# A change to a kernel

A Trainium2 kernel in raw Bass. Each change is traced through the code before it is run; then its result is given, and at the end why.

## The inputs

From the reference program:

~~~python
D_MODEL = 1024
BATCH = 1
SEQ = 128
DEPTH = 2
DEC_BATCH = 1
DEC_SEQ = 256
PAST_LEN = 128
GRID_W = 64
N_EVEN = (DEPTH + 1) // 2
N_ODD = DEPTH // 2
EPS = 1e-6
GN_EPS = 64e-5
ROPE_BASE = 10000.0
Q_BLOCK = 128
H_A = 4
DK_A = 64
DV_A = 128
ALPHA_RANK = 16
GATE_NORM = 16.0
CHUNK = 64
H_B = 8
N_B = 64
W_LORA = 64
A_LORA = 64
G_LORA = 128
H_C = 8
Q_RANK = 256
KV_RANK = 128
NOPE_C = 64
ROPE_C = 32
DV_C = 64
H_D = 4
DH_D = 64
DV_D = 128
N_EXPERTS = 16
N_GROUPS = 4
EXPERTS_PER_GROUP = N_EXPERTS // N_GROUPS
TOP_K = 2
D_FF_EXPERT = 512
MIX_WIDTH = H_A * DV_A + H_B * N_B
EVEN_SPLITS = (H_A * DK_A, H_A * DK_A, H_A * DV_A, H_A * DV_A, 2 * ALPHA_RANK,
               H_B * N_B, H_B * N_B, H_B * N_B, 2 * W_LORA, 2 * A_LORA, G_LORA)
ODD_SPLITS = (Q_RANK, KV_RANK, ROPE_C, H_D * 2 * DH_D, H_D * 2 * DH_D, H_D * DV_D)
EVEN_COLS = sum(EVEN_SPLITS)
ODD_COLS = sum(ODD_SPLITS)
kernel_name = 'hybrid_diffusion_prefix_trunk_step'
~~~

The reference program's inputs, by name, type and shape:

~~~text
x_prompt: float32 [1, 128, 1024]
x_sample: float32 [1, 256, 1024]
state_gla: float32 [1, 1, 2, 4, 64, 128]
state_rwkv: float32 [1, 1, 2, 8, 64, 64]
cache_mla_ckv: float32 [1, 1, 128, 128]
cache_mla_krope: float32 [1, 1, 128, 32]
cache_diff_k: float32 [1, 1, 4, 2, 128, 64]
cache_diff_v: float32 [1, 1, 4, 128, 128]
c: float32 [1, 1024]
c_ctx: float32 [1024]
norm_g: float32 [2, 2, 1024]
w_mod: float32 [2, 1024, 6144]
b_mod: float32 [2, 6144]
ev_w_in: float32 [1, 1024, 3488]
gla_a_up: float32 [1, 2, 16, 256]
gla_a_b: float32 [1, 2, 256]
gla_o_g: float32 [1, 128]
rw_w0: float32 [1, 2, 512]
rw_w2: float32 [1, 2, 64, 512]
rw_a0: float32 [1, 2, 512]
rw_a2: float32 [1, 2, 64, 512]
rw_g2: float32 [1, 128, 512]
rw_kk: float32 [1, 512]
rw_ka: float32 [1, 512]
rw_rk: float32 [1, 8, 64]
rw_gn_g: float32 [1, 512]
rw_gn_b: float32 [1, 512]
ev_w_out: float32 [1, 1024, 1024]
od_w_in: float32 [1, 1024, 1952]
mla_qa_g: float32 [1, 256]
mla_q_up: float32 [1, 256, 768]
mla_kva_g: float32 [1, 128]
mla_kv_up: float32 [1, 128, 1024]
mla_qn_g: float32 [1, 96]
mla_kn_g: float32 [1, 96]
diff_qn_g: float32 [1, 64]
diff_kn_g: float32 [1, 64]
diff_lam: float32 [1, 4, 64]
diff_subln_g: float32 [1, 128]
od_w_out: float32 [1, 1024, 1024]
moe_w_router: float32 [1024, 16]
moe_b_router: float32 [16]
moe_w_gate: float32 [2, 16, 1024, 512]
moe_w_up: float32 [2, 16, 1024, 512]
moe_w_down: float32 [2, 16, 512, 1024]
~~~

## The kernel

This version passes the check below. Parts that the changes do not touch are left out, as marked.

~~~python
import math
from contextlib import ExitStack
import concourse.bass as bass
from concourse import mybir
F32 = mybir.dt.float32
I32 = mybir.dt.int32
ALU = mybir.AluOpType
ACT = mybir.ActivationFunctionType
AX = mybir.AxisListType
P = 128
D = 1024
KD = D // P
TILES = 3
NTOK = TILES * P
# ... lines 15 to 17 left out
NE = 16
FF = 512
KF = FF // P
SLOTS = 3
# ... lines 22 to 42 left out
NX = (2 * NTOK - NE) // P
ROWS = (NE + NX) * P
# ... lines 45 to 62 left out
def bc(ap, axis, n):
    a = ap.unsqueeze(axis)
    shape = list(a.shape)
    shape[axis] = n
    return a.broadcast_to(shape)
def build(nc, io, known):
    seen = {}
    count = {"pe": 0, "act": 0, "dve": 0, "pool": 0}
    with ExitStack() as ctx:
# ... lines 72 to 74 left out
        def sem(name):
            if name not in sems:
                sems[name] = ctx.enter_context(nc.semaphore(name))
            return sems[name]
        for e in count:
            sem(e)
        def tick(engine, *name):
            count[engine] += 1
            if name:
                seen[name] = (engine, count[engine])
            return sem(engine), 1
        def when(*name):
            engine, value = known.get(name, ("pe", 1)) if known is not None else ("pe", 1)
            if known and name not in known:
                raise KeyError(name)
            return sem(engine), value
        def end(engine, stage):
            seen[("end", engine, stage)] = (engine, count[engine])
# ... lines 93 to 98 left out
        PB = ctx.enter_context(nc.psum_tensor("PB", [P, 8, 512], F32))
        cst = sb("cst", NCONST)
        cols = sb("cols", NCOL)
        x = sb("x", TILES * D)
        hT = sb("hT", KD * NTOK)
        ring = sb("ring", SLOTS * CHUNK)
        gate = sb("gate", 2 * 2 * D)
        modT = sb("modT", 2 * 96)
        mulA = sb("mulA", 4 * KD * 2)
        scT = sb("scT", 16)
        small = sb("small", 256)
        brout = sb("brout", 16)
        wrout = sb("wrout", KD * NE)
# ... lines 112 to 114 left out
        Xd = nc.dram_tensor("dispatched", (ROWS, D), F32, kind="Internal").ap()
        Yd = nc.dram_tensor("expert_out", (ROWS, D), F32, kind="Internal").ap()
        arena_words = 26704
        arena = sb("arena", arena_words)
        def C(name, lo=0, n=None):
            s, w = _C[name]
            return cst[:, s + lo:s + (w if n is None else lo + n)]
        xv = x[:, :].rearrange("p (t d) -> p t d", t=TILES)
        hTv = hT[:, :].rearrange("p (k n) -> p k n", k=KD)
# ... lines 124 to 129 stand in the diff
        def carve(at):
            pos = [at]
# ... lines 132 to 140 left out
        oG = take(2 * 512).rearrange("p (t n) -> p t n", t=2)
# ... lines 142 to 158 left out
        aup = take(512)
        w2 = take(512)
# ... lines 161 to 167 stand in the diff
        xn = tokm.rearrange("p (b c) n -> p b (c n)", b=2)
        take = carve(0)
# ... lines 170 to 191 left out
        xb = take(2 * D).rearrange("p (b d) -> p b d", b=2)
        xT = take(2 * D).rearrange("p (b n) -> p b n", b=2)
# ... lines 194 to 196 left out
        yb = take(2 * D).rearrange("p (b d) -> p b d", b=2)
# ... lines 198 to 200 left out
        yg = slots_x[:, 0:6 * D].rearrange("p (c d) -> p c d", c=6)
        assert 2 * D + 2 * FF == TILES * D
        htok = arena[:, 3 * CHUNK + 2 * D:3 * CHUNK + 2 * D + TILES * D].rearrange("p (t d) -> p t d", t=TILES)
# ... lines 204 to 206 left out
            a, w = _M[name]
            return cmoe[:, a:a + w]
# ... lines 209 to 220 stand in the diff
        stream += [("mix", MIX_OOUT + n, ("outp", 1, n)) for n in range(2)]
        where, landed = {}, {}
        cnt = [0] * SLOTS
        for i, (kind, src, name) in enumerate(stream):
            s = (i if i < first else i - first) % SLOTS
            cnt[s] += 1
            where[name], landed[name] = s, 16 * cnt[s]
        w_land = [sem(f"w_landed{s}") for s in range(SLOTS)]
# ... lines 229 to 240 left out
        half = NE // 2
        per = [sum(1 for n in stream[:first] if where[n[2]] == m) for m in range(SLOTS)]
        per1 = [sum(1 for n in stream[first:] if where[n[2]] == m) for m in range(SLOTS)]
        for n in stream[first:]:
            landed[n[2]] += 16 * half
# ... lines 246 to 250 left out
        for l in range(2):
            ring_base = [16 * (per[m] + l * (half + per1[m])) for m in range(SLOTS)]
            base_loop.append(loop(blk, l * NE, 2, [w_land, w_land1], [ring_base, [16 * half * l] * 3],
                                  (x_land, 16 * half * l), (y_st, 16 * half * l + 16)))
            ext = [sem(f"ext{l}_w_landed{m}") for m in range(3)]
# ... lines 256 to 261 stand in the diff
            owner = [None] * SLOTS
            def load(kind, src, name):
                s = where[name]
# ... lines 265 to 267 left out
                dram = io["w_mod"][src[0], src[1]] if kind == "mod" else io["w_mix"][src]
                sp.dma_start(ring[:, s * CHUNK:(s + 1) * CHUNK], dram).then_inc(w_land[s], 16)
# ... lines 270 to 274 left out
            def experts(l):
# ... lines 276 to 289 left out
                n_extra = nc.sync.value_load(xtab[0:1, 7:8], min_val=0, max_val=NX)
                with sp.If(n_extra > 0):
                    X = extra_loop[l]
                    sp.wait_ge(*steps_of(L, "gu", None, NE - 1))
                    sp.wait_ge(*steps_of(L, "dn", None, NE - 1))
                    with sp.Fori(0, NX) as i:
                        e = nc.sync.value_load(xtab[0:1, bass.ds(i, 1)], min_val=0, max_val=NE - 1)
                        weights(X, l, i, 0, 0, e)
                        sp.wait_ge(*steps_of(X, "xT_p", i, -1))
                        sp.dma_start(xb[:, 0, :], Xd[bass.ds(i * P + NE * P, P), :]).then_inc(X["rows"][0][0], 16)
                sp.wait_ge(*when("y_all", l))
            for item in stream[:first]:
                load(*item)
            experts(0)
            for item in stream[first:]:
# ... lines 305 to 307 left out
        def _(pool):
# ... lines 309 to 323 left out
            def late_rows(g):
                meet(pool, "pool", f"units{g}")
                dma(rowsG, io["rows_gain"].partition_broadcast(P), "ld_late")
# ... lines 327 to 335 stand in the diff
                        if v > 1:
                            pool.wait_ge(*when("t1", *w, v - 1))
# ... lines 338 to 348 stand in the diff
                for h in range(4):
                    r = 64 * (h % 2)
# ... lines 351 to 370 left out
            def experts(l):
                meet(pool, "pool", f"mixer{l}")
                dma(cmoe, io["consts_moe"], "ld_cmoe")
                pool.wait_ge(sem("xd_zero"), 32)
                pool.wait_ge(*when("rows", l))
                for t in range(TILES):
                    pool.wait_ge(*when("htok", l, t))
                    for ch in range(2):
                        pool.indirect_dma_start(
                            Xd, bass.IndirectOffsetOnAxis(ap=rows_i[:, 3 * ch + t:3 * ch + t + 1], axis=0),
# ... lines 381 to 383 left out
                with pool.Fori(0, half) as i:
                    for b in range(2):
                        pool.wait_ge(*steps_of(L, "xT_p", i, b - 2))
                        pool.dma_start(xb[:, b, :], Xd[bass.ds(i * 2 * P + b * P, P), :]).then_inc(x_land[b], 16)
                pool.wait_ge(*when("y_all", l))
                for t in range(TILES):
                    for ch in range(2):
                        pool.indirect_dma_start(
                            yg[:, 3 * ch + t, :], None, Yd,
# ... lines 393 to 420 left out
        def _(pe):
            reader = [None] * 8
            def claim(b, *name):
                if reader[b] is not None:
                    pe.wait_ge(*when(*reader[b]))
                reader[b] = name
            def mm(out, lhsT, rhs, start=True, stop=True, **k):
                return nc.tensor.matmul(out, lhsT, rhs, start=start, stop=stop, **k)
            def tp(out, in_, n=P):
                return nc.tensor.transpose(out, in_, ident[0:n, 0:n])
            def chunk_landed(*name):
                pe.wait_ge(w_land[where[name]], landed[name])
                return slot[where[name]]
            def mod_chunk(l, n, bank):
                w = chunk_landed("modp", l, n)
                claim(bank, "modT", l, n)
                for j in range(4):
                    for k in range(KD):
# ... lines 439 to 448 stand in the diff
                    claim(4 + n % 2, "gate", l, n)
                    mm(PB[:, 4 + n % 2, :], C("ones"), xn[:, 0, 512 * (n % 2):512 * (n % 2) + 512])\
# ... lines 451 to 460 left out
            def project(name, tiles, chunks, width):
                bank = 0
                for n in range(chunks):
                    w = chunk_landed(*name, n)
                    ncol = min(512, width - 512 * n)
                    for i, t in enumerate(tiles):
                        claim(bank % 4, *name, "evac", n, i)
                        for k in range(KD):
                            ins = mm(PB[:, bank % 4, 0:ncol], hTv[:, k, t * P:(t + 1) * P], w[:, k, 0:ncol],
                                     k == 0, k == KD - 1)
                        bank += 1
                        ins.then_inc(*tick("pe", *name, "p", n, i))
                    seen[(*name, n)] = ("pe", count["pe"])
# ... lines 474 to 479 left out
            def gla(g, w, combo):
                u = (g, w)
                for i, d in combo:
                    pe.wait_ge(*when("loT", g, i))
                claim(0, "ga_z", *u)
                for i, d in combo:
                    ins = mm(PB[:, 0, 256 * d:256 * d + 256], loT[0:32, i, 3, :], aup[0:32, 256 * d:256 * d + 256])
# ... lines 487 to 491 left out
                for i, d in combo:
                    inc, rest = (C("le"), C("gt")) if d == 0 else (C("ge"), C("lt"))
                    la = tmpE[0][:, 256 * d:256 * d + 256]
                    mm(PB[:, 1, 256 * d:256 * d + 256], inc, la)
                    mm(PB[:, 2, 256 * d:256 * d + 256], rest, la)
                    for j in range(2):
                        ins = mm(PB[:, 3, 4 * d + 2 * j:4 * d + 2 * j + 2], la[:, 128 * j:128 * j + 128], C("half"))
# ... lines 499 to 508 left out
                for d in range(2):
                    pe.wait_ge(*when("gqkT", *u, d))
                    for h in range(4):
                        r, j = 64 * (h % 2), h // 2
                        ins = mm(PB[:, 6 + h % 2, 256 * d + 128 * j:256 * d + 128 * j + 128],
# ... lines 514 to 516 left out
                for i, d in combo:
                    claim(d, "gout", *u, d)
                    for h in range(4):
                        mm(PB[:, d, 128 * h:128 * h + 128], G4[:, h, 128 * d:128 * d + 128],
                           E[:, i, EV + 128 * h:EV + 128 * h + 128], h == 0, False, skip_group_check=True)
                for n in range(2):
                    for i, d in combo:
# ... lines 524 to 526 left out
                        for j in range(2):
                            mm(PB[r:r + CH, d, 256 * j:256 * j + 256], TT[d][:, j, r:r + CH], SG[:, d, j, :],
                               False, n == 1, skip_group_check=True)
                        claim(2 + d, "gS", *u, d, n)
                        for j in range(2):
                            ins = mm(PB[:, 2 + d, 256 * j:256 * j + 256],
# ... lines 533 to 535 left out
            def rwkv(g, i, d):
                u = (g, i, d)
                inc, exc = (C("le"), C("lt")) if d == 0 else (C("ge"), C("gt"))
                r = 64 * d
                claim(d, "r_zw", *u)
                mm(PB[:, d, :], loT[r:r + 64, i, 0, :], w2[r:r + 64, :]).then_inc(*tick("pe", "zw", *u))
                claim(2 + d, "r_za", *u)
                mm(PB[:, 2 + d, :], loT[r:r + 64, i, 1, :], a2[r:r + 64, :]).then_inc(*tick("pe", "zr", *u))
# ... lines 544 to 546 left out
                mm(PB[:, 4, :], inc, lw)
                claim(5, "e_exc", *u)
                mm(PB[:, 5, :], exc, lw)
                claim(6, "e_wc", *u)
                for j in range(4):
                    ins = mm(PB[:, 6, 2 * j:2 * j + 2], lw[:, 128 * j:128 * j + 128], C("half"))
                ins.then_inc(*tick("pe", "rcum", *u))
# ... lines 554 to 559 stand in the diff
                    claim(p, "TT", *u, p)
                    f = (2 * hf + p) * 128
                    for a in range(4):
                        ins = tp(PB[:, p, 128 * a:128 * a + 128], tokm[:, a, f:f + 128])
                    ins.then_inc(*tick("pe", "tT", *u, p))
                for p in range(2):
                    pe.wait_ge(*when("TT", *u, p))
                    T = TT[p]
                    for b in range(2):
                        r = 64 * b
                        claim(2 + 2 * p + b, "G", *u, p)
                        for a in range(2):
                            ins = mm(PB[:, 2 + 2 * p + b, 256 * a:256 * a + 256], T[r:r + 64, 2 + a, :], T[r:r + 64, 0:2, :])
                    ins.then_inc(*tick("pe", "gram", *u, p))
                    for b in range(2):
                        r, bank = 64 * b, (6 if p == 0 else 0) + b
# ... lines 576 to 582 stand in the diff
                            pe.wait_ge(*when("XT0", *u, p))
                        else:
                            pe.wait_ge(*when("X", *u, p, v - 1))
                        pe.wait_ge(*when("LJ", *u, p, v))
                        claim(6 + p, "T1", *u, p, v)
                        for b in range(2):
                            h = 2 * p + b
                            ins = mm(PB[:, 6 + p, 128 * b:128 * b + 128], LJ4[:, h, :], X4[:, h, :])
                        ins.then_inc(*tick("pe", "t1", *u, p, v))
                    for p in range(2):
# ... lines 593 to 595 left out
                        if v < 5:
                            claim(6 + p, "X", *u, p, v)
                            for b in range(2):
                                h = 2 * p + b
                                ins = mm(PB[:, 6 + p, 256 + 128 * b:384 + 128 * b], XT4[:, h, :], T14[:, h, :])
                            ins.then_inc(*tick("pe", "dx", *u, p, v))
                        claim(p, "XT", *u, p, v)
                        for b in range(2):
# ... lines 604 to 611 stand in the diff
                        if n:
                            pe.wait_ge(*when("S", *u, p, 0))
                        claim(2 + p, "RH", *u, p, n)
                        for b in range(2):
                            h = 2 * p + b
                            V = E[:, i, EVB + (4 * hf + h) * 64:EVB + (4 * hf + h + 1) * 64]
                            mm(PB[r:r + CH, 2 + p, 64 * b:64 * b + 64], G4[:, h, 256 + r:256 + r + CH], V, b == 0, False,
                               skip_group_check=True)
                        mm(PB[r:r + CH, 2 + p, 0:128], TT[p][:, 0, r:r + CH], SR[:, d, 2 * hf + p, :], False, True,
                           skip_group_check=True).then_inc(*tick("pe", "rh", *u, p, n))
                    claim(4, "Y", *u, n)
                    for h in range(4):
                        V = E[:, i, EVB + (4 * hf + h) * 64:EVB + (4 * hf + h + 1) * 64]
                        mm(PB[r:r + CH, 4, 64 * h:64 * h + 64], G4[:, h, 384 + r:384 + r + CH], V, h == 0, False,
                           skip_group_check=True)
                    for p in range(2):
                        mm(PB[r:r + CH, 4, 128 * p:128 * p + 128], TT[p][:, 1, r:r + CH], SR[:, d, 2 * hf + p, :],
                           False, False, skip_group_check=True)
                    for p in range(2):
# ... lines 631 to 634 left out
                        for b in range(2):
                            h = 2 * p + b
                            ins = mm(PB[r:r + CH, p, 64 * b:64 * b + 64], XT4[:, h, r:r + CH], RH[:, 64 * h:64 * h + 64],
                                     skip_group_check=True)
                        ins.then_inc(*tick("pe", "uu", *u, p, n))
                    for p in range(2):
                        pe.wait_ge(*when("U", *u, p, n))
                        claim(6 + p, "S", *u, p, n)
                        f = (2 * hf + p) * 128
                        mm(PB[:, 6 + p, 0:128], tokm[r:r + CH, 2, f:f + 128], UU[r:r + CH, 128 * p:128 * p + 128],
                           True, False, skip_group_check=True)
                        mm(PB[:, 6 + p, 0:128], tokm[r:r + CH, 3, f:f + 128], E[r:r + CH, i, EVB + f:EVB + f + 128],
                           False, True, skip_group_check=True).then_inc(*tick("pe", "su", *u, p, n))
                    for h in range(4):
                        ins = mm(PB[r:r + CH, 4, 64 * h:64 * h + 64], G4[:, h, 128 + r:128 + r + CH],
# ... lines 650 to 658 left out
            def even_out(g, i, t):
                pe.wait_ge(sem("ld_late"), 32 * (g + 1))
                claim(5, "omix", g, i)
                mm(PB[:, 5, :], loT[:, i, 2, :], g2w).then_inc(*tick("pe", "gm", g, i))
                mixed_T(("omix", g, i), lambda k: (oG if k < 4 else yR)[:, i, 128 * (k % 4):128 * (k % 4) + 128], t, 0)
# ... lines 664 to 670 left out
            def router(l):
# ... lines 672 to 676 left out
                for t in range(TILES):
                    for k in range(KD):
                        ins = mm(PB[:, 0, 16 * t:16 * t + 16], hTv[:, k, t * P:(t + 1) * P],
                                 wrout[:, 16 * k:16 * k + 16], k == 0, k == KD - 1)
# ... lines 681 to 691 left out
                for t in range(TILES + 1):
                    for q in range(t):
                        ins = mm(PB[:, 1, 16 * t:16 * t + 16], M("ones"), mask[:, 16 * q:16 * q + 16], q == 0,
                                 t == TILES and q == t - 1)
                    if t < TILES:
                        mm(PB[:, 1, 16 * t:16 * t + 16], M("earlier"), mask[:, 16 * t:16 * t + 16], t == 0, True)
# ... lines 698 to 734 left out
            def experts(l):
# ... lines 736 to 755 left out
                with pe.If(n_extra > 0):
                    X = extra_loop[l]
                    for step in ("hT_v", "y_a", "y_v"):
                        pe.wait_ge(*steps_of(L, step, None, NE - 1))
# ... lines 760 to 765 left out
            def odd_keys_queries():
# ... lines 767 to 785 left out
                for kt in range(4):
                    pe.wait_ge(*when("cqT", [0, 3, 1, 2][kt]))
                    for b in range(2):
                        claim(2 + b, "k_raw", kt)
                        ins = mm(PB[:, 2 + b, :], ckT[:, kt, :], kvup[:, 512 * b:512 * b + 512])
# ... lines 791 to 810 left out
            def attend():
# ... lines 812 to 825 left out
                def scores(u):
                    q, kk, vs, n = operands(u)
                    claim(u % 2, "prob", u)
                    mm(PB[:, u % 2, 0:128 * n], q, kk).then_inc(*tick("pe", "sc", u))
# ... lines 830 to 836 left out
                def values(u):
# ... lines 838 to 841 left out
                    for k, v in enumerate(vs):
                        ins = mm(PB[:, 4 + u % 2, 0:w], probT[:, u % 2, k, :], v, k == 0, k == len(vs) - 1)
# ... lines 844 to 858 left out
            pe.wait_ge(*when("scT"))
            for n in range(EARLY_MODS):
                mod_chunk(0, n, n % 2)
            norm(0, 0)
            for g, tiles in enumerate(((0,), (1, 2))):
# ... lines 864 to 877 left out
                    lora_T(g, i)
                for w, combo in enumerate(COMBOS[g]):
# ... lines 880 to 887 stand in the diff
                for i, t in enumerate(tiles):
                    even_out(g, i, t)
                end("pe", f"out_g{g}")
            for l in range(2):
# ... lines 892 to 904 left out
                project(("outp", l), (0, 1, 2), 2, D)
# ... lines 906 to 911 left out
        def _(act):
            def step(ins, *name):
                ins.then_inc(*tick("act", *name))
                act.wait_ge(sem("act"), count["act"])
# ... lines 916 to 942 left out
            def gla(g, w):
# ... lines 944 to 948 left out
                fn(t1, t1, ACT.Ln, "ln", *u, bias=1.0)
# ... lines 950 to 957 left out
            def rwkv(g, i, d):
# ... lines 959 to 968 left out
                for hf in range(2):
                    w = (g, i, d, hf)
                    act.wait_ge(*when("tT", *w, 0))
                    if hf:
# ... lines 973 to 1000 left out
            def store(L, i, c, b, row):
# ... lines 1002 to 1006 left out
                act.dma_start(Yd[row, :], yb[:, b, :]).then_inc(L["stores"][0][b], 16)
            def experts(l):
# ... lines 1009 to 1018 left out
                for n in (NE - 2, NE - 1):
                    store(L, None, n, n % 2, slice(n * P, (n + 1) * P))
                n_extra = nc.scalar.value_load(xtab[0:1, 7:8], min_val=0, max_val=NX)
                with act.If(n_extra > 0):
                    X = extra_loop[l]
                    for b in range(2):
                        act.wait_ge(*loads_of(L, y_st[b], L["stores"][1], None, NE - 2 + b))
                    with act.Fori(0, NX) as i:
                        rows_copy(X, i, 0, 0)
                        silu(X, i, 0, 0)
                        store(X, i, 0, 0, bass.ds(i * P + NE * P, P))
                    act.wait_ge(*loads_of(X, X["stores"][0][0], X["stores"][1], None, NX - 1))
                for b in range(2):
                    act.wait_ge(*loads_of(L, y_st[b], L["stores"][1], None, NE - 2 + b))
                fn(small[:, 254:255], small[:, 75:76], ACT.Copy, "y_all", l)
# ... lines 1034 to 1046 stand in the diff
                    fn(E[:, i, EGL:EGL + 128], E[:, i, EGL:EGL + 128], ACT.Sigmoid, "lora", g, i)
                    root("kk", g, i)
                for w, combo in enumerate(COMBOS[g]):
                    gla(g, w)
                    for i, d in combo:
# ... lines 1052 to 1056 left out
            for l in range(2):
# ... lines 1058 to 1089 left out
                for t in range(TILES):
# ... lines 1091 to 1094 left out
                    seen[("htok", l, t)] = ("act", count["act"])
# ... lines 1096 to 1099 left out
        def _(dve):
            V = nc.vector
            def step(ins, *name):
                ins.then_inc(*tick("dve", *name))
                dve.wait_ge(sem("dve"), count["dve"])
# ... lines 1105 to 1113 left out
            def red(out, a, *name, op=ALU.add):
                step(V.tensor_reduce(out, a, AX.X, op), *name)
            def rstd(n, scale, eps, *name):
                ts(small[:, 0:n], small[:, 0:n], scale, eps, ALU.mult, ALU.add, "var", *name)
# ... lines 1118 to 1120 left out
            def mod_chunk(l, n, bank):
                dve.wait_ge(*when("modp", l, n))
                tt(modTv[:, l, 4 * n:4 * n + 4, :], PB[:, bank, 0:8].rearrange("p (j c) -> p j c", c=2),
                   bc(cols[:, COL_BM + 48 * l + 4 * n:COL_BM + 48 * l + 4 * n + 4], 2, 2), ALU.add, "modT", l, n)
                for s in range(2):
                    if n == 6 * s + 3:
# ... lines 1127 to 1137 stand in the diff
                        dve.wait_ge(*when("spread", l, n - 2))
                    col = modTv[:, l, 24 * s + 16 + 4 * h:24 * s + 20 + 4 * h, c]
                    tt(xn[:, 0, 512 * h:512 * h + 512].rearrange("p (j n) -> p j n", j=4), bc(ident, 1, 4), bc(col, 2, P),
# ... lines 1141 to 1144 left out
            def gate_copy(l, n):
                s, c, h = n // 4, n // 2 % 2, n % 2
                dve.wait_ge(*when("spread", l, n))
                cp(gatev[:, c, s, 512 * h:512 * h + 512], PB[:, 4 + n % 2, :], "gate", l, n)
            def norm(l, s):
                cp(small[:, 72:73], small[:, 70:71], "norm_in", l, s)
                dve.wait_ge(*when("sq", l, s, TILES - 1))
                r = rstd(TILES, 1.0 / D, EPS, "norm", l, s)
# ... lines 1153 to 1156 left out
                for t in range(TILES):
                    cond = 0 if t == 0 else 1
                    dve.wait_ge(*when("xnT", l, s, t, 0))
                    for k in range(4):
                        ts(hTv[:, k, t * P:(t + 1) * P], PB[:, 6, 128 * k:128 * k + 128],
                           mulAv[:, l, s, k, cond:cond + 1], modTv[:, l, 24 * s + k, cond:cond + 1],
                           ALU.mult, ALU.add, *(("hT", l, s, t, 0) if k == 3 else ()))
# ... lines 1164 to 1174 left out
            def prepare(g, i):
# ... lines 1176 to 1185 left out
                tt(h8(kk), h8(kk), bc(r, 2, 64), ALU.mult)
# ... lines 1187 to 1189 left out
            def gla(g, w, combo, done):
# ... lines 1191 to 1193 left out
                tt(la, PB[:, 0, :], R(rowsE, "gla_a_b"), ALU.add, "ga_z", *u)
                dve.wait_ge(*when("ln", *u))
                stt(la, la, 0.0, t1, ALU.min, ALU.subtract, "la", *u)
                dve.wait_ge(*when("g_exp", *u))
                for i, d in combo:
# ... lines 1199 to 1206 left out
                for d in range(2):
                    m = C("le") if d == 0 else C("ge")
                    for b in range(2):
                        tt(G4[:, b:4:2, 128 * d:128 * d + 128],
                           PB[:, 6 + b, 256 * d:256 * d + 256].rearrange("p (j n) -> p j n", j=2), bc(m, 1, 2),
                           ALU.mult, *(("gatt", *u) if b and d else ()))
                for n in range(2):
                    for i, d in combo:
                        c = n if d == 0 else 1 - n
                        dve.wait_ge(*when("gu", *u, d, n))
                        tt(tmpE[1].rearrange("p (j n) -> p j n", j=2), PB[:, 2 + d, :].rearrange("p (j n) -> p j n", j=2),
                           bc(C("bdg"), 1, 2), ALU.mult)
                        for j in range(2):
                            q = 16 + 4 * d + 2 * j + c
                            stt(SG[:, d, j, :], SG[:, d, j, :], small[:, q:q + 1],
                                tmpE[1][:, 256 * j:256 * j + 256], ALU.mult, ALU.add, *(("gS", *u, d, n) if j else ()))
                for i, d in combo:
                    if i not in done:
                        cp(oG[:, i, :], PB[:, d, :], "gout", *u, d)
                        done.add(i)
                    else:
                        tt(oG[:, i, :], oG[:, i, :], PB[:, d, :], ALU.add, "gout", *u, d)
            def rwkv(g, i, d, first):
# ... lines 1230 to 1232 left out
                tt(tmpE[0], PB[:, d, :], R(rowsE, "rw_w0", 512 * d, 512), ALU.add, "r_zw", *u)
                dve.wait_ge(*when("zr", *u))
                tt(tmpE[1], PB[:, 2 + d, :], R(rowsE, "rw_a0", 512 * d, 512), ALU.add, "r_za", *u)
# ... lines 1236 to 1240 left out
                stt(tokm[:, 3, :], tmpE[1], -1.0, R(rowsE, "rw_ka"), ALU.add, ALU.mult)
                stt(tokm[:, 3, :], tokm[:, 3, :], 1.0, kb, ALU.add, ALU.mult)
                tt(tokm[:, 3, :], tokm[:, 3, :], tmpE[2], ALU.mult, "tokm", *u)
                lvl, lvl_t = (C("lvl0"), C("lvl1")) if d == 0 else (C("lvl1"), C("lvl0"))
                strict = cst[:, _C["lt" if d == 0 else "gt"][0]:_C["lt" if d == 0 else "gt"][0] + 256]
                for hf in range(2):
                    w = (g, i, d, hf)
                    dve.wait_ge(*when("tT", *w, 1))
                    cp(TB.rearrange("p a n -> p (a n)"), PB[:, 1, :], "TT", *w, 1)
                    for p in range(2):
                        h = slice(2 * p, 2 * p + 2)
                        dve.wait_ge(*when("gram", *w, p))
                        tt(G4[:, h, :].rearrange("p h (a n) -> p (h a) n", a=2),
                           PB[:, 2 + 2 * p:4 + 2 * p, :].rearrange("p h (a n) -> p (h a) n", a=2),
                           bc(strict, 1, 4), ALU.mult, "G", *w, p)
                        dve.wait_ge(*when("gramL", *w, p))
                        b0 = 6 if p == 0 else 0
                        tt(T14[:, h, :], PB[:, b0:b0 + 2, 0:128], bc(lvl_t[:, 0:128], 1, 2), ALU.mult, "X0", *w, p)
# ... lines 1259 to 1265 stand in the diff
                            if v < 5:
                                dve.wait_ge(*when("dx", *w, p, v))
                                tt(X4[:, h, :], X4[:, h, :], PB[:, 6 + p, 256:512].rearrange("p (h n) -> p h n", h=2),
                                   ALU.subtract, "X", *w, p, v)
# ... lines 1270 to 1277 stand in the diff
                        for p in range(2):
                            dve.wait_ge(*when("rh", *w, p, n))
                            ts(RH[r:r + CH, 128 * p:128 * p + 128], PB[r:r + CH, 2 + p, 0:128], -1.0, None, ALU.mult, None,
                               "RH", *w, p, n)
                        for p in range(2):
                            j = 2 * hf + p
                            dve.wait_ge(*when("su", *w, p, n))
                            tmp = SG_tmp[:, 128 * p:128 * p + 128]
                            tt(tmp, SR[:, d, j, :], PB[:, 6 + p, 0:128], ALU.add)
                            stt(SR[:, d, j, :], tmp, small[:, 32 + 2 * j + c:33 + 2 * j + c], C("bdr"), ALU.mult, ALU.mult,
                                "S", *w, p, n)
                        dve.wait_ge(*when("yy", *w, n))
                        yo = yR[r:r + CH, i, 256 * hf:256 * hf + 256]
                        if first:
# ... lines 1292 to 1297 stand in the diff
                tt(tmp, o, o, ALU.mult)
                red(small[:, 0:4], h8(tmp, 4))
                r = rstd(4, 1.0 / 128, EPS, "og", g, i)
                tt(h8(o, 4), h8(o, 4), bc(r, 2, 128), ALU.mult)
                tt(h8(o, 4), h8(o, 4), bc(R(rowsG, "gla_o_g"), 1, 4), ALU.mult)
# ... lines 1303 to 1306 left out
                tt(h8(y), h8(y), bc(small[:, 8:16], 2, 64), ALU.subtract)
# ... lines 1308 to 1310 left out
                tt(h8(y), h8(y), bc(r, 2, 64), ALU.mult)
                tt(y, y, R(rowsG, "rw_gn_g"), ALU.mult)
                tt(y, y, R(rowsG, "rw_gn_b"), ALU.add)
                tt(h8(tmp), h8(E[:, i, EVB:EVB + 512]), bc(bon[:, i, :], 2, 64), ALU.mult)
                tt(y, y, tmp, ALU.add)
# ... lines 1316 to 1322 left out
            def residual(l):
                bank = 0
                for n in range(2):
                    for t in range(TILES):
# ... lines 1327 to 1331 left out
                        tt(xs, xs, tmp, ALU.add)
                        bank += 1
            def route(l):
# ... lines 1335 to 1346 left out
                tie = bc(C("tie").rearrange("p (e j) -> p e j", e=4), 1, 12)
                dve.wait_ge(sem("ld_router"), 32)
                dve.wait_ge(*when("scores", l))
                tt(v16(sel), v16(s), bc(brout[:, :], 1, TILES), ALU.add)
                tt(v44(c1), bc(v4(sel), 2, 4), bc(v4(sel), 3, 4), ALU.is_gt)
                tt(v44(c2), bc(v4(sel), 2, 4), bc(v4(sel), 3, 4), ALU.is_equal)
                tt(v44(c2), v44(c2), tie, ALU.mult)
                tt(c1, c1, c2, ALU.add)
# ... lines 1355 to 1358 left out
                tt(v44(c1[:, 0:48]), bc(v4(gsc), 2, 4), bc(v4(gsc), 3, 4), ALU.is_gt)
                tt(v44(c2[:, 0:48]), bc(v4(gsc), 2, 4), bc(v4(gsc), 3, 4), ALU.is_equal)
                tt(v44(c2[:, 0:48]), v44(c2[:, 0:48]), tie[:, 0:TILES], ALU.mult)
                tt(c1[:, 0:48], c1[:, 0:48], c2[:, 0:48], ALU.add)
                red(grank[:, 0:12], c1[:, 0:48].rearrange("p (g j) -> p g j", j=4))
                ts(grank[:, 0:12], grank[:, 0:12], 0.5, None, ALU.is_lt, None)
                tt(v4(mask), v4(mask), bc(grank[:, 0:12], 2, 4), ALU.mult, "mask", l)
# ... lines 1366 to 1368 left out
                tt(v16(gw), v16(gw), bc(rec[:, 0:TILES], 2, 16), ALU.mult)
                dve.wait_ge(sem("ld_cmoe"), 16 * (l + 1))
                tri = M("tri16").rearrange("p (e j) -> p e j", e=16)
                tt(big.rearrange("p (t e j) -> p t e j", t=TILES, e=16), bc(v16(mask), 2, 16), bc(tri, 1, TILES), ALU.mult)
# ... lines 1373 to 1380 left out
                tt(xbk, xbk, ov, ALU.add)
                tt(big[:, 0:256].rearrange("p (e j) -> p e j", e=16), bc(xbk, 1, 16), tri, ALU.mult)
                red(off, big[:, 0:256].rearrange("p (e j) -> p e j", e=16))
                tt(cum, off, xbk, ALU.add)
                ts(ov, off, float(CAP), float((NE - 1) * P), ALU.mult, ALU.add)
                tt(ov, ov, M("row0"), ALU.subtract)
                ts(ge, PB[:, 1, 0:48], CAP - 0.5, None, ALU.is_ge, None)
                tt(v16(row), PB[:, 1, 0:48].rearrange("p (t e) -> p t e", e=16), bc(M("row0"), 1, TILES), ALU.add,
# ... lines 1389 to 1420 left out
            def experts(l):
# ... lines 1422 to 1437 left out
                with dve.If(n_extra > 0):
                    X = extra_loop[l]
                    for b in range(2):
                        dve.wait_ge(*loads_of(L, y_st[b], L["stores"][1], None, NE - 2 + b))
# ... lines 1442 to 1471 left out
            def odd_prepare():
# ... lines 1473 to 1509 left out
                for kt in range(4):
# ... lines 1511 to 1517 left out
                    cp(hv[:, :, 64:96], bc(kr, 1, 8))
# ... lines 1519 to 1545 left out
            def attend():
# ... lines 1547 to 1558 left out
                def out(u):
# ... lines 1560 to 1569 left out
                    else:
                        tt(rec, rec, small[:, 62:63], ALU.mult)
                        stt(o, PB[:, 4 + u % 2, 0:128], rec, o, ALU.mult, ALU.add, "ov", u)
# ... lines 1573 to 1588 left out
            step(V.memset(zeros, 0.0), "zeros")
# ... lines 1590 to 1594 left out
            for n in range(EARLY_MODS):
                mod_chunk(0, n, n % 2)
            norm(0, 0)
# ... lines 1598 to 1604 stand in the diff
                    step(V.memset(RH, 0.0))
                    step(V.memset(UU, 0.0))
# ... lines 1607 to 1622 left out
                for w, combo in enumerate(COMBOS[g]):
                    gla(g, w, combo, done)
# ... lines 1625 to 1632 stand in the diff
                        dve.wait_ge(*when("state_out_p", d))
                        cp(stg[:, d, :], PB[:, d, :], "state_out", d)
# ... lines 1635 to 1656 left out
def constants():
# ... lines 1658 to 1660 left out
    c = np.zeros((P, NCONST), np.float32)
# ... lines 1662 to 1678 left out
    put("one", 1.0)
    m = np.zeros((P, NMOE), np.float32)
    for name, v in (("earlier", a < b), ("ones", 1.0), ("row0", np.arange(NE) * P), ("extra", np.arange(80) // 16),
# ... lines 1682 to 1696 left out
def layout(i):
    import numpy as np
    def blocks(w):
        n = -(-w.shape[1] // 512) * 512
        w = np.concatenate([w, np.zeros((w.shape[0], n - w.shape[1]), w.dtype)], 1) if n != w.shape[1] else w
        return w.reshape(KD, P, n // 512, 512).transpose(2, 1, 0, 3).reshape(n // 512, P, CHUNK)
# ... lines 1703 to 1706 left out
    a["x"] = np.concatenate([i["x_prompt"].reshape(1, P, D), i["x_sample"].reshape(2, P, D)], 0)
# ... lines 1708 to 1711 left out
    for l in range(2):
        for m, n in enumerate(("moe_w_gate", "moe_w_up")):
            a[f"w_moe{l}{m}"] = i[n][l].reshape(NE, KD, P, FF).transpose(0, 2, 1, 3).reshape(NE, P, CHUNK)
        a[f"w_moe{l}2"] = i["moe_w_down"][l].reshape(NE, KF, P, D).transpose(0, 2, 1, 3).reshape(NE, P, CHUNK)
# ... lines 1716 to 1721 left out
    a["w_router"] = i["moe_w_router"].reshape(KD, P, NE).transpose(1, 0, 2).reshape(P, KD * NE)
# ... lines 1723 to 1755 left out
~~~

## The check

Each version is built for the chip and then run in the instruction-level simulator with its race detector on. The run must end, and the outputs must be finite and agree with the reference within bounds. A version can fail by a data race, a semaphore race, a deadlock, NaN or inf, wrong values, a read of memory that it has not written, or a refusal by the build. The simulator fills memory that was never written with NaN and refuses most reads of bytes that still belong to an earlier tile. The race detector takes semaphore waits and drains, with what follows from them, as order. Queue order serves between TensorE's matmuls and transposes, except in the row-tile case below; on another engine it does not order a compute instruction's write after an earlier compute instruction's read, whatever the distance. It also counts as data races, when nothing orders them, two engines on one PSUM bank and 32-partition quadrant, reads included; two matmuls from different row tiles of one tiling mode into one bank and quadrant; and two Pool instructions in which different Q7 cores both read or both write the same 16 partitions, the cores being counted from each operand's start partition. A wait on an engine's compute instruction covers its earlier compute instructions. Most reads of SBUF or PSUM bytes last written under another tensor's name are refused, padding included.

## Change 1, to the kernel above

~~~diff
--- before.py
+++ after.py
@@ -124,6 +124,8 @@
         slot = [ring[:, s * CHUNK:(s + 1) * CHUNK].rearrange("p (k n) -> p k n", k=KD) for s in range(SLOTS)]
         slot_dn = [ring[:, s * CHUNK:(s + 1) * CHUNK].rearrange("p (k n) -> p k n", k=KF) for s in range(SLOTS)]
         gatev = gate[:, :].rearrange("p (c s d) -> p c s d", c=2, s=2)
+        msum = gate[:, 0:2 * D].rearrange("p (b c n) -> p b c n", b=2, c=2)
+        zeros = gate[:, 2 * D:3 * D]
         modTv = modT[:, :].rearrange("p (l j c) -> p l j c", l=2, c=2)
         mulAv = mulA[:, :].rearrange("p (l s k c) -> p l s k c", l=2, s=2, c=2)
         ident = C("ident")
@@ -161,7 +163,6 @@
         a2 = take(512)
         rowsG = tokm.rearrange("p a n -> p (a n)")[:, 0:NROW_G]
         g2w = tokm[:, 3, :]
-        zeros = oG.rearrange("p t n -> p (t n)")
         TT = (TA, TB)
         tmpE = X4.rearrange("p h n -> p (h n)"), XT4.rearrange("p h n -> p (h n)"), T14.rearrange("p h n -> p (h n)")
         stg = G4
@@ -209,12 +210,14 @@
         def R(rows, name, lo=0, n=None):
             s, w = _R[name]
             return rows[:, s + lo:s + (w if n is None else lo + n)]
-        EARLY_MODS = 4
-        mods_in = [[(0, n) for n in range(EARLY_MODS, 12)], [(1, n) for n in range(12)]]
+        EARLY_MODS, PIECES, LEVELS = 4, 14, 5
+        later = [(0, n) for n in range(EARLY_MODS, 12)] + [(1, n) for n in range(12)]
+        in_group0 = 4 * PIECES // KD
+        mods_in = [later[:in_group0], later[in_group0:]]
         stream = [("mod", (0, n), ("modp", 0, n)) for n in range(EARLY_MODS)]
         for g in range(2):
             stream += [("mix", MIX_EIN + n, ("ein", g, n)) for n in range(7)]
-            stream += [("mod", ln, ("modp", *ln)) for ln in mods_in[g]]
+            stream += [("mod", ln, ("msum", *ln)) for ln in mods_in[g]]
         stream += [("mix", MIX_EOUT + n, ("outp", 0, n)) for n in range(2)]
         first = len(stream)
         stream += [("mix", MIX_OIN + n, ("oin", n)) for n in range(4)]
@@ -256,6 +259,11 @@
             extra_loop.append(loop(steps(f"ext{l}"), 0, 1, [ext], [[0] * 3],
                                    ([sem(f"ext{l}_x_landed")], 0), ([sem(f"ext{l}_y_stored")], 16)))
         COMBOS = [[((0, 0), (0, 1))], [((0, 0), (1, 1)), ((1, 0), (0, 1))]]
+        def summed_before(g, i, d, hf):
+            h = 4 * g + 2 * [u for combo in COMBOS[g] for u in combo].index((i, d)) + hf
+            return later[PIECES * max(h - 1, 0) // KD:PIECES * h // KD]
+        def summed_last(g):
+            return later[PIECES * 3 // KD:in_group0] if g == 0 else later[PIECES * 11 // KD:]
         block = ctx.enter_context(nc.Block())
         @block.sync
         def _(sp):
@@ -327,9 +335,31 @@
                 dma(g2w, io["rw_g2"], "ld_late")
             nc.gpsimd.memset(SG, 0.0).then_inc(*tick("pool", "SG0"))
             nc.gpsimd.memset(SR, 0.0).then_inc(*tick("pool", "SR0"))
-            def level_blocks(g, i, d, hf):
+            def mod_piece(e):
+                if e >= KD * len(later):
+                    return
+                m, k = e // KD, e % KD
+                w = slot[where[("msum", *later[m])]]
+                if k == 0:
+                    pool.wait_ge(w_land[where[("msum", *later[m])]], landed[("msum", *later[m])])
+                    if m > 1:
+                        pool.wait_ge(*when("modp", *later[m - 2]))
+                for c in range(2):
+                    acc, s = msum[:, m % 2, c, :], scT[:, 2 * k + c:2 * k + c + 1]
+                    if k:
+                        pool.wait_ge(sem("pool"), summed[c])
+                        ins = nc.gpsimd.scalar_tensor_tensor(out=acc, in0=w[:, k, :], scalar=s, in1=acc, op0=ALU.mult,
+                                                             op1=ALU.add)
+                    else:
+                        ins = nc.gpsimd.tensor_scalar(acc, w[:, k, :], s, None, ALU.mult)
+                    ins.then_inc(*tick("pool", *(("msum", *later[m]) if k == KD - 1 and c else ())))
+                    summed[c] = count["pool"]
+            summed = [0, 0]
+            def level_blocks(g, i, d, hf, e):
                 lvl = C("lvl0") if d == 0 else C("lvl1")
                 for v in range(1, 6):
+                    if v > 1:
+                        mod_piece(e + v - 2)
                     for p in range(2):
                         w = (g, i, d, hf, p)
                         pool.wait_ge(*when("G", *w))
@@ -338,11 +368,16 @@
                         nc.gpsimd.tensor_tensor(LJ4[:, 2 * p:2 * p + 2, :], G4[:, 2 * p:2 * p + 2, 0:128],
                                                 bc(lvl[:, 128 * v:128 * v + 128], 1, 2), ALU.mult)\
                             .then_inc(*tick("pool", "LJ", *w, v))
+                for k in range(LEVELS - 1, PIECES):
+                    mod_piece(e + k)
             def units(g):
+                e = PIECES * 4 * g
                 for combo in COMBOS[g]:
                     for i, d in combo:
                         for hf in range(2):
-                            level_blocks(g, i, d, hf)
+                            level_blocks(g, i, d, hf, e)
+                            e += PIECES
+            pool.wait_ge(*when("scT"))
             units(0)
             late_rows(0)
             for d in range(2):
@@ -439,10 +474,14 @@
                         ins = mm(PB[:, bank, 2 * j:2 * j + 2], w[:, k, 128 * j:128 * j + 128], scT[:, 2 * k:2 * k + 2],
                                  k == 0, k == KD - 1)
                 ins.then_inc(*tick("pe", "modp", l, n))
-            fill = [list(m) for m in mods_in]
-            def filler(g):
-                if fill[g]:
-                    mod_chunk(*fill[g].pop(0), 5)
+            def mod_columns(l, n):
+                pe.wait_ge(*when("msum", l, n))
+                claim(5, "modT", l, n)
+                for j in range(4):
+                    for c in range(2):
+                        ins = mm(PB[:, 5, 2 * j + c:2 * j + c + 1], msum[:, later.index((l, n)) % 2, c, 128 * j:128 * j + 128],
+                                 C("one"))
+                ins.then_inc(*tick("pe", "modp", l, n))
             def spread_gates(l):
                 for n in range(8):
                     pe.wait_ge(*when("diag", l, n))
@@ -554,6 +593,8 @@
                 pe.wait_ge(*when("tokm", *u))
                 for hf in range(2):
                     rwkv_half(g, i, d, hf)
+                    for ln in summed_before(g, i, d, hf):
+                        mod_columns(*ln)
             def rwkv_half(g, i, d, hf):
                 u = (g, i, d, hf)
                 for p in range(2):
@@ -576,7 +617,6 @@
                         claim(bank, "X0", *u, p)
                         ins = mm(PB[:, bank, 0:128], T[r:r + 64, 0, :], T[r:r + 64, 2, :])
                     ins.then_inc(*tick("pe", "gramL", *u, p))
-                filler(g)
                 for v in range(1, 6):
                     for p in range(2):
                         if v == 1:
@@ -604,8 +644,6 @@
                             h = 2 * p + b
                             ins = mm(PB[:, p, 128 * b:128 * b + 128], T14[:, h, :], XT4[:, h, :])
                         ins.then_inc(*tick("pe", "dxt", *u, p, v))
-                    if v == 3:
-                        filler(g)
                 for n, c in enumerate((0, 1) if d == 0 else (1, 0)):
                     r = CH * c
                     for p in range(2):
@@ -880,8 +918,8 @@
                     gla(g, w, combo)
                     for i, d in combo:
                         rwkv(g, i, d)
-                while fill[g]:
-                    filler(g)
+                for ln in summed_last(g):
+                    mod_columns(*ln)
                 end("pe", f"units{g}")
                 if g == 0:
                     states_T("state_out", lambda d, j: SR[:, d, j, :], ("S", 0, 0, 1, 1, 1, 1))
@@ -1034,13 +1072,14 @@
             act.wait_ge(sem("ld_const"), 32)
             fn(scT[:, :], cols[:, COL_C:COL_C + 16], ACT.Silu, "scT")
             norm(0, 0)
-            act.wait_ge(*when("zeros"))
-            act.dma_start(Xd.rearrange("(b p) d -> p b d", p=P), bc(zeros, 1, NE + NX)).then_inc(sem("xd_zero"), 16)
-            act.dma_start(Yd[NE * P:ROWS, :].rearrange("(b p) d -> p b d", p=P), bc(zeros, 1, NX)).then_inc(sem("xd_zero"), 16)
             for g, tiles in enumerate(((0,), (1, 2))):
                 if g:
                     meet(act, "act", "out_g0")
                 copies(("ein", g), tiles, 7, EVEN, E)
+                if g == 0:
+                    act.wait_ge(*when("zeros"))
+                    act.dma_start(Xd.rearrange("(b p) d -> p b d", p=P), bc(zeros, 1, NE + NX)).then_inc(sem("xd_zero"), 16)
+                    act.dma_start(Yd[NE * P:ROWS, :].rearrange("(b p) d -> p b d", p=P), bc(zeros, 1, NX)).then_inc(sem("xd_zero"), 16)
                 for i in range(len(tiles)):
                     act.wait_ge(*when("e_ready", g, i))
                     fn(E[:, i, EWL:EWL + 128], E[:, i, EWL:EWL + 128], ACT.Tanh)
@@ -1127,11 +1166,9 @@
                         ng = bc(cols[:, COL_NG + 8 * (2 * l + s):COL_NG + 8 * (2 * l + s) + 8], 2, 2)
                         stt(mulAv[:, l, s, :, :], modTv[:, l, 24 * s + 8:24 * s + 16, :], 1.0, ng, ALU.add, ALU.mult,
                             "mulA", l, s)
-            fill = [list(m) for m in mods_in]
-            def filler(g):
-                if fill[g]:
-                    mod_chunk(*fill[g].pop(0), 5)
             def spread_gates(l):
+                if l == 0:
+                    dve.wait_ge(sem("xd_zero"), 32)
                 for n in range(8):
                     s, c, h = n // 4, n // 2 % 2, n % 2
                     if n > 1:
@@ -1259,7 +1296,6 @@
                         tt(X4[:, h, :], bc(ident, 1, 2), T14[:, h, :], ALU.subtract)
                         tt(T14[:, h, :], G4[:, h, 0:128], bc(lvl[:, 0:128], 1, 2), ALU.mult)
                         tt(XT4[:, h, :], bc(ident, 1, 2), T14[:, h, :], ALU.subtract, "XT0", *w, p)
-                    filler(g)
                     for v in range(1, 6):
                         for p in range(2):
                             h = slice(2 * p, 2 * p + 2)
@@ -1270,8 +1306,6 @@
                             dve.wait_ge(*when("dxt", *w, p, v))
                             tt(XT4[:, h, :], XT4[:, h, :], PB[:, p, 0:256].rearrange("p (h n) -> p h n", h=2),
                                ALU.subtract, "XT", *w, p, v)
-                        if v == 4:
-                            filler(g)
                     for n in range(2):
                         c = (n, 1 - n)[d]
                         r = CH * c
@@ -1292,6 +1326,8 @@
                             cp(yo, PB[r:r + CH, 4, 0:256], "Y", *w, n)
                         else:
                             tt(yo, yo, PB[r:r + CH, 4, 0:256], ALU.add, "Y", *w, n)
+                    for ln in summed_before(g, i, d, hf):
+                        mod_chunk(*ln, 5)
             def even_out(g, i):
                 dve.wait_ge(sem("ld_late"), 32 * (g + 1))
                 o, y, tmp = oG[:, i, :], yR[:, i, :], tmpE[0]
@@ -1598,7 +1634,6 @@
             for g, tiles in enumerate(((0,), (1, 2))):
                 copies(("ein", g), tiles, 7, EVEN, E)
                 if g == 0:
-                    dve.wait_ge(sem("xd_zero"), 32)
                     dve.wait_ge(sem("ld_even"), 16 * 5)
                     dve.wait_ge(*when("SG0"))
                     dve.wait_ge(*when("SR0"))
@@ -1625,8 +1660,8 @@
                     for i, d in combo:
                         rwkv(g, i, d, i not in done_y)
                         done_y.add(i)
-                while fill[g]:
-                    filler(g)
+                for ln in summed_last(g):
+                    mod_chunk(*ln, 5)
                 end("dve", f"units{g}")
                 if g == 0:
                     for d in range(2):
~~~

### Trace

1. Hunks in order.
 - Views: `msum = gate[:, 0:2 * D]` (2 buffers by 2 columns by 512), and `zeros` moves from `oG` to `gate[:, 2 * D:3 * D]`.
 - Constants: `PIECES` 14, `LEVELS` 5, the list `later`, `in_group0`, `mods_in`; later chunks are renamed `"msum"` in `stream`.
 - New helpers `summed_before` and `summed_last`.
 - Pool: `mod_piece`, called from `level_blocks`; `units` carries `e`; a wait on `scT`.
 - PE: `mod_columns` on bank 5 replaces `filler`; it is called after each `rwkv_half` and at the end of each group.
 - ACT: the DMAs of `zeros` move after the copies of group 0.
 - DVE: `mod_chunk(*ln, 5)` on the same lists; the `xd_zero` wait moves into `spread_gates(0)`.

2. Sizes of the lists. `later` has 8 + 12 = 20 chunks: index 0 is (0,4), 5 is (0,9), 6 is (0,10), 7 is (0,11), 8 is (1,0), 19 is (1,11). `in_group0 = 4 * 14 // 8 = 7`, so group 0 streams indices 0 to 6 and group 1 streams 7 to 19. Pool pieces number 160. Group 0 has 4 half units, 56 pieces, which is exactly 7 chunks. Group 1 starts at `e = 56` and has 8 half units, 112 piece calls for 104 pieces; `if e >= KD * len(later): return` closes the excess. Per half unit, v = 2..5 takes pieces 0 to 3 and `range(4, 14)` takes the rest, so none is skipped.

3. Operands of `mod_piece`. `w[:, k, :]` is 512 words in `ring`, `acc` is 512 words in `gate`, and `s` is a [P, 1] column of `scT`, all in SBUF, so the rule that GpSimd cannot access PSUM is kept. For k = 0 `tensor_scalar` writes `acc` before any read. For k > 0 `pool.wait_ge(sem("pool"), summed[c])` orders the read of the earlier sum. `pool.wait_ge(*when("scT"))` orders the read of `scT`. `w` is covered by the `w_land` wait. Release of the ring slot by SP is in left-out lines 265 to 267 and cannot be judged.

4. Do `zeros` and `msum` collide? Columns 0 to 2047 against 2048 to 3071 of `gate`: they are disjoint. `spread_gates(0)` writes gates, reaching the `zeros` columns when c = 1, and now starts with `dve.wait_ge(sem("xd_zero"), 32)`; both DMAs add 16, total 32. The shape is 1024 words as before. `gate_copy` over `msum` follows `when("spread", l, n)`, a PE instruction. The PE call site is left out, but `xn` aliases `tokm` and `spread_gates` reads `modTv` columns of the `later` chunks, so that use belongs after the units. No fault is shown here.

5. `mod_columns` arithmetic: `lhsT` is 128 partitions by 128 columns of `msum`, and the moving operand is `C("one")`. Constants include `put("one", 1.0)`; the width is in left-out lines. The sum over partitions of `w[p, k, :] * scT[p, 2k + c]` over k gives the same product as the old k loop. The eight columns 2j + c match `PB[:, bank, 0:8]` in the DVE reader. The matmuls use the default `start=True`; as the Trainium skill's PSUM page has it, a first matmul clears written bits and not data, and each column is one matmul with no accumulation, so the columns survive.

6. Is bank 5 safe against the other users? `claim(5, "modT", l, n)` waits for the previous reader and records the new one, and `even_out` and `rwkv` claim 5 also. DVE reads bank 5 after `when("modp", l, n)`. Ordering rests on the names being unique, since `tick` executes `seen[name] = (engine, count[engine])` and a second use of a name overwrites the first value. The next step tests uniqueness.

7. Run `summed_before` by hand with bounds `14 * max(h - 1, 0) // 8` to `14 * h // 8`.
 - h = 0: [0:0], empty. h = 1: [0:1]. h = 2: [1:3]. h = 3: [3:5].
 - `summed_last(0)`: `14 * 3 // 8 = 5` to 7, so [5:7].
 - Group 1, first half unit (i, d, hf) = (0, 0, 0): h = 4 + 0 + 0 = 4, bounds 42 // 8 = 5 to 56 // 8 = 7, so [5:7] again.
 - h = 5: [7:8]. h = 6: [8:10]. h = 11: 140 // 8 = 17 to 154 // 8 = 19. `summed_last(1)`: [19:], one chunk.
 So indices 5 and 6, chunks (0,9) and (0,10), are listed twice: once at the end of group 0 and once after the first half unit of group 1. Nothing in `summed_before` excludes h = 4, and both PE and DVE call it for that unit.

8. What value does a wait on the duplicated name take? PE's `.then_inc(*tick("pe", "modp", l, n))` runs twice for (0,9); `seen` keeps the later PE count. Likewise DVE's `"modT", l, n` in `tt(...)` keeps the later DVE count. `when` reads `known.get(name, ...)`, one value per name. The caller that supplies `known` is not printed, but the signature and the placeholder `("pe", 1)` when it is `None` show a table made by an earlier trace of the same code. It therefore holds the group 1 values, larger than those of group 0, since `count` only rises.

9. Follow group 0. After its units PE runs `for ln in summed_last(g): mod_columns(*ln)`. For (0,9) it waits on `msum`, claims bank 5 against the reader of (0,8), index 4, and increments its semaphore through the matmul. For (0,10), `claim(5, "modT", 0, 10)` finds `reader[5] = ("modT", 0, 9)` and waits for `when("modT", 0, 9)`, the DVE count reached in group 1 after half unit h = 4.
 DVE runs `mod_chunk(0, 9, 5)` in group 0 and first executes `dve.wait_ge(*when("modp", 0, 9))`, the PE count reached in group 1 after half unit h = 4. PE cannot reach that count, being held before the matmuls of (0,10). DVE cannot reach its own, being held in group 0. Each waits for the other for ever.

10. Can any other increment release them? The PE semaphore is raised only by PE ticks and the DVE semaphore by DVE ticks, and each queue is stopped at its wait. Pool gives no help. Its own wait at index 7, `pool.wait_ge(*when("modp", *later[m - 2]))`, names index 5, so it also needs the second PE tick. That wait stands at v = 2 of h = 4, ahead of `LJ` for v = 2, which PE needs inside `rwkv_half` before the second `mod_columns(0, 9)`: a second cycle on the same duplicate.

11. Could something fail earlier? In group 0 through h = 3 the names for indices 0 to 4 are unique. Pool's index 2 waits for index 0's `modp`. Index 2 starts at piece 16, inside h = 1 at k = 0, v = 4, while PE does index 0 after `rwkv_half` of h = 1. That half needs `LJ` for v = 4 and 5 of h = 1, so is there an earlier cycle? Piece offset: h = 1 has `e = 14`; v = 2 gives piece 14, v = 3 gives 15, v = 4 gives 16, which is m = 2, k = 0, so `mod_piece(16)` waits for `modp` of index 0. The list for h = 1 is `later[0:1]`, run after `rwkv_half(…, 1)`, which waits for `LJ` at v = 4. Pool issues that `LJ` only after `mod_piece(16)`. This is a cycle too, and it is met first, in group 0's second half unit.

12. Step 11 corrects the order of discovery: the first stop is at h = 1. PE is inside `rwkv_half` waiting for `LJ` v = 4, Pool waits for `modp` (0,4), and DVE waits for `dx`/`dxt` from PE. The lines `pe.wait_ge(*when("LJ", *u, p, v))`, the order of `mod_piece` before the `LJ` product, and `mod_columns` after `rwkv_half` are all printed. Either cycle suffices, and neither depends on timing.

13. Weighing: the accesses to `gate`, the operands and the bank 5 use show no earlier fault. Both circular waits are certain on every schedule, and the first blocks the run in group 0. The forecast is that instructions wait on each other for ever.

Verdict before the run: it deadlocks (chance of passing: 3 in 100).

### Result

The version was refused by the build.

~~~text
ValueError: I-394: Engine Pool is invalid for TensorScalarPtr instruction. Must be DVE. A scalar_tensor_tensor runs only on the Vector engine (DVE), and the compiler refuses the program. Use nc.vector.scalar_tensor_tensor
  line 381, in _: units(0)
  line 378, in units: level_blocks(g, i, d, hf, e)
  line 362, in level_blocks: mod_piece(e + v - 2)
  line 351, in mod_piece: ins = nc.gpsimd.scalar_tensor_tensor(out=acc, in0=w[:, k, :], scalar=s, in1=acc, op0=ALU.mult,
~~~

## Trying a fix

The message refuses `nc.gpsimd.scalar_tensor_tensor` in `mod_piece`: that instruction runs only on DVE. Piece 0 has k = 0 and passes with `tensor_scalar`; piece 1, called at v = 3, takes the new k > 0 branch and stops the build. Step 3 checked memory, not engine support. A repair must multiply and add separately on Pool, with the product in words of its own: columns 3072 to 4095 of `gate` lie beyond `msum` and `zeros`. Each add waits for its product, and each product for the previous add. The refusal also hides the circular waits of steps 7 to 12. Calls of `summed_before` must precede the half unit on PE and DVE alike, because "G" claims bank 5 too, and h = 4 must give an empty list.

~~~diff
--- before.py
+++ after.py
@@ -127,4 +127,5 @@
         msum = gate[:, 0:2 * D].rearrange("p (b c n) -> p b c n", b=2, c=2)
         zeros = gate[:, 2 * D:3 * D]
+        mprod = gate[:, 3 * D:4 * D].rearrange("p (c n) -> p c n", c=2)
         modTv = modT[:, :].rearrange("p (l j c) -> p l j c", l=2, c=2)
         mulAv = mulA[:, :].rearrange("p (l s k c) -> p l s k c", l=2, s=2, c=2)
@@ -262,5 +263,5 @@
         def summed_before(g, i, d, hf):
             h = 4 * g + 2 * [u for combo in COMBOS[g] for u in combo].index((i, d)) + hf
-            return later[PIECES * max(h - 1, 0) // KD:PIECES * h // KD]
+            return later[PIECES * max(h - 1, 4 * g) // KD:PIECES * h // KD]
         def summed_last(g):
             return later[PIECES * 3 // KD:in_group0] if g == 0 else later[PIECES * 11 // KD:]
@@ -349,6 +350,7 @@
                     if k:
                         pool.wait_ge(sem("pool"), summed[c])
-                        ins = nc.gpsimd.scalar_tensor_tensor(out=acc, in0=w[:, k, :], scalar=s, in1=acc, op0=ALU.mult,
-                                                             op1=ALU.add)
+                        nc.gpsimd.tensor_scalar(mprod[:, c, :], w[:, k, :], s, None, ALU.mult).then_inc(*tick("pool"))
+                        pool.wait_ge(sem("pool"), count["pool"])
+                        ins = nc.gpsimd.tensor_tensor(acc, acc, mprod[:, c, :], ALU.add)
                     else:
                         ins = nc.gpsimd.tensor_scalar(acc, w[:, k, :], s, None, ALU.mult)
@@ -593,7 +595,7 @@
                 pe.wait_ge(*when("tokm", *u))
                 for hf in range(2):
-                    rwkv_half(g, i, d, hf)
                     for ln in summed_before(g, i, d, hf):
                         mod_columns(*ln)
+                    rwkv_half(g, i, d, hf)
             def rwkv_half(g, i, d, hf):
                 u = (g, i, d, hf)
@@ -1283,4 +1285,6 @@
                 for hf in range(2):
                     w = (g, i, d, hf)
+                    for ln in summed_before(g, i, d, hf):
+                        mod_chunk(*ln, 5)
                     dve.wait_ge(*when("tT", *w, 1))
                     cp(TB.rearrange("p a n -> p (a n)"), PB[:, 1, :], "TT", *w, 1)
@@ -1327,6 +1331,4 @@
                         else:
                             tt(yo, yo, PB[r:r + CH, 4, 0:256], ALU.add, "Y", *w, n)
-                    for ln in summed_before(g, i, d, hf):
-                        mod_chunk(*ln, 5)
             def even_out(g, i):
                 dve.wait_ge(sem("ld_late"), 32 * (g + 1))
~~~

The Pool operations left are `tensor_scalar`, which the build already accepted for piece 0, and `tensor_tensor`, which the kernel already uses. At h = 1 PE now issues chunk (0,4) before the half unit, so piece 16 can be released; group 1 starts with an empty list, so every name is used once. The risks are left-out uses of the last quarter of `gate`, the place of `spread_gates(0)`, the width of `C("one")` and the ring release. None shows as a fault, so a pass is likelier than not. Chance of passing: 77 in 100.

The patched version passed the check.

The pass confirms the split multiply and add, and that the patched version runs to its end; it was not run on a chip. It tested no hunk alone, so neither the moved calls nor the empty list is proven necessary. The patch cures the fault and gives up the fused instruction. "each product for the previous add" is false at k = 1, where the wait is for the k = 0 `tensor_scalar`. "A repair must multiply and add separately on Pool" is too strict: the message itself names DVE, and the split is what keeps the sums on Pool. "must precede the half unit" is too strict as well: with two `msum` buffers and this wait order, the calls have to stand ahead of the first `LJ` wait on PE whose product stands behind them on Pool, in matching places on PE and DVE. "h = 4 must give an empty list" names one way to list each chunk once.

## Why change 1 failed

An engine can run only the instructions built for it, whatever memory its operands lie in. Here that rule comes from the message: a `scalar_tensor_tensor` belongs to the Vector engine. Before the change PE made these sums with matmuls in `mod_chunk`, and the printed Pool arithmetic was the `tensor_tensor` for `LJ4`, which the build had accepted, so no fused instruction stood on Pool in the printed lines.

On a chip. The build refuses this version, so no program exists and nothing reaches a chip.

The trace in hindsight. Step 3 went wrong. It tested the new operands for memory ("so the rule that GpSimd cannot access PSUM is kept") and the order of their accesses, and assumed that Pool offers the fused instruction. The printed code gave a reason to ask: no other printed Pool line uses this opcode, and the printed `stt` calls stand under DVE. That is a hint; the rule itself is the message's.

No run shows the two cycles. Step 11's follows from the printed lines; the one built on step 7 also rests on step 8's reading of `known`, whose caller is not printed. The patched version has neither: `max(h - 1, 4 * g)` makes the list at h = 4 empty, and PE and DVE now handle index 0 before the half unit h = 1, so the wait of `mod_piece(16)` no longer depends on the `LJ` behind it. Steps 12 and 13 were false in calling a cycle the first failure, since the build refuses earlier. Step 13 also went too far in calling both circular waits certain: the second rests on that unprinted caller, and the first cycle would stop the run before it.

To carry over. When a change moves arithmetic to another engine, check that each new instruction is one that engine may issue, as well as that its operands lie in memory it can reach. Pool accepts `tensor_tensor` here but not `scalar_tensor_tensor`.
